# A change to a kernel

A Trainium2 kernel in Tile for eight cores. Each change is traced through the code before it is run; then its result is given, and at the end why.

## The inputs

From the reference program:

~~~python
D_MODEL = 1024
BATCH = 1
SEQ = 512
DEPTH = 2
HEAD_DIM = 64
ROPE_THETA = 10000.0
EPS = 1e-6
DIL_GROUPS = ((128, 1), (512, 4), (2048, 16))
DIL_HEADS_PER_GROUP = D_MODEL // 256
DIL_HEADS = len(DIL_GROUPS) * DIL_HEADS_PER_GROUP
DIL_WIDTH = DIL_HEADS * HEAD_DIM
DIL_OUT_WIDTH = DIL_HEADS_PER_GROUP * HEAD_DIM
CONV_CH = D_MODEL // 2
CONV_WIDTH = 31
DIFF_HEADS = D_MODEL // 256
DIFF_WIDTH = DIFF_HEADS * 2 * HEAD_DIM
ATTN_BLOCK = 128
D_FF = ((8 * D_MODEL // 3 + 127) // 128) * 128
N_BRANCH = 3
IN_SPLIT_SIZES = (DIL_WIDTH, DIL_WIDTH, DIL_WIDTH, DIFF_WIDTH, DIFF_WIDTH, DIFF_WIDTH,
                  2 * CONV_CH, N_BRANCH * D_MODEL)
IN_WIDTH = sum(IN_SPLIT_SIZES)
kernel_name = 'hybrid_gated_dilated_conv_diffattn_macaron'
_drawn_inputs = setup_float32
def setup_float32(seed: int = 0) -> dict:
    key = jax.random.key(0)
    ks = iter(jax.random.split(key, 32))
    nrm = lambda shape, scale: scale * jax.random.normal(next(ks), shape, jnp.float32)
    gain = lambda shape: 1.0 + nrm(shape, 0.02)
    L = DEPTH
    return {
        'x': nrm((BATCH, SEQ, D_MODEL), 1.0),
        'ffn1_norm_pre': gain((L, D_MODEL)),
        'ffn1_norm_post': gain((L, D_MODEL)),
        'ffn1_w_gate': nrm((L, D_MODEL, D_FF), D_MODEL ** -0.5),
        'ffn1_w_up': nrm((L, D_MODEL, D_FF), D_MODEL ** -0.5),
        'ffn1_w_down': nrm((L, D_FF, D_MODEL), D_FF ** -0.5),
        'mix_norm_pre': gain((L, D_MODEL)),
        'mix_norm_post': gain((L, D_MODEL)),
        'w_in': nrm((L, D_MODEL, IN_WIDTH), D_MODEL ** -0.5),
        'b_gate': nrm((L, N_BRANCH * D_MODEL), 0.1),
        'conv_w': nrm((L, CONV_WIDTH, CONV_CH), CONV_WIDTH ** -0.5),
        'conv_b': nrm((L, CONV_CH), 0.02),
        'conv_norm_g': gain((L, CONV_CH)),
        'conv_norm_b': nrm((L, CONV_CH), 0.02),
        'lambda_q1': nrm((L, HEAD_DIM), 0.1),
        'lambda_k1': nrm((L, HEAD_DIM), 0.1),
        'lambda_q2': nrm((L, HEAD_DIM), 0.1),
        'lambda_k2': nrm((L, HEAD_DIM), 0.1),
        'diff_subln': gain((L, 2 * HEAD_DIM)),
        'w_proj_a': nrm((L, DIL_OUT_WIDTH, D_MODEL), DIL_OUT_WIDTH ** -0.5),
        'w_proj_b': nrm((L, CONV_CH, D_MODEL), CONV_CH ** -0.5),
        'w_proj_c': nrm((L, DIFF_WIDTH, D_MODEL), DIFF_WIDTH ** -0.5),
        'w_out': nrm((L, D_MODEL, D_MODEL), D_MODEL ** -0.5),
        'ffn2_norm_pre': gain((L, D_MODEL)),
        'ffn2_norm_post': gain((L, D_MODEL)),
        'ffn2_w_gate': nrm((L, D_MODEL, D_FF), D_MODEL ** -0.5),
        'ffn2_w_up': nrm((L, D_MODEL, D_FF), D_MODEL ** -0.5),
        'ffn2_w_down': nrm((L, D_FF, D_MODEL), D_FF ** -0.5),
    }
def setup_float32(seed=0):
    import zlib
    import numpy as np
    out = dict(_drawn_inputs(seed))
    spreads = {}
    factors = {'ffn1_norm_post': 3.378,
     'mix_norm_post': 2.727,
     'conv_norm_g': 10.805,
     'conv_norm_b': 3.861,
     'diff_subln': 10.222,
     'ffn2_norm_pre': 4.348,
     'ffn2_norm_post': 17.835}
    for name, (base, spread) in spreads.items():
        noise = np.random.default_rng([zlib.crc32(name.encode()), seed]).standard_normal(out[name].shape)
        drawn = base * np.exp(spread * noise) if base else spread * noise
        out[name] = __import__('jax').numpy.asarray(drawn.astype(out[name].dtype))
    for name, factor in factors.items():
        out[name] = (out[name] * factor).astype(out[name].dtype)
    return out
def setup_inputs():
    return {k: jnp.asarray(v).astype(jnp.bfloat16) for k, v in setup_float32(0).items()}
~~~

## The kernel

This version passes the check below. Parts that the changes do not touch are left out, as marked.

~~~python
import math
from contextlib import ExitStack
import ml_dtypes
import numpy as np
import concourse.bass as bass
from concourse import mybir
from concourse.kernels.custom_comms import mesh
BF = mybir.dt.bfloat16
F32 = mybir.dt.float32
I32 = mybir.dt.int32
ALU = mybir.AluOpType
ACT = mybir.ActivationFunctionType
AX = mybir.AxisListType
G8 = [list(range(8))]
MESH = ("core_a", "core_b", "hbm")
# ... lines 16 to 21 stand in the diff
DIL_W = 768
DIFF_Q = 2304
CONV0 = 3840
GATE0 = 4864
def input_shard_spec():
    return {
        "ffn1_w_gate": (None, None, MESH),
        "ffn1_w_up": (None, None, MESH),
        "ffn1_w_down": (None, MESH, None),
        "ffn2_w_gate": (None, None, MESH),
        "ffn2_w_up": (None, None, MESH),
        "ffn2_w_down": (None, MESH, None),
        "w_proj_a": (None, None, MESH),
        "w_proj_b": (None, None, MESH),
        "w_proj_c": (None, None, MESH),
# ... lines 37 to 39 left out
        "conv_norm_g": (None, MESH),
        "conv_norm_b": (None, MESH),
    }
def _lam_init(layer):
    return 0.8 - 0.6 * math.exp(-0.3 * layer)
def _tables():
    bf = ml_dtypes.bfloat16
    c = {}
    c["ident"] = np.eye(128, dtype=np.float32).astype(bf)
    inv = 10000.0 ** (-np.arange(0, 64, 2, dtype=np.float32) / 64)
    ang = np.arange(512, dtype=np.float32)[None, :] * inv[:, None]
    cos = np.concatenate([np.cos(ang)] * 2, 0)
    sin = np.concatenate([np.sin(ang)] * 2, 0)
    c["cos"] = np.concatenate([cos, cos]).astype(bf)
    c["sin"] = np.concatenate([sin, sin]).astype(bf)
    qsc = np.ones((128, 3), np.float32)
# ... lines 56 to 62 stand in the diff
        r[i + 32, i] = 1.0
    rr = np.zeros((128, 128), np.float32)
    rr[:64, :64] = r
    rr[64:, 64:] = r
    c["rotT"] = rr.T.copy().astype(bf)
    q = np.arange(128)[:, None]
    k = np.arange(128)[None, :]
    m = np.zeros((2, 128, 3, 512), np.float32)
    for b in range(4):
        dist = (3 - b) * 128 + q - k
        causal = dist >= 0
        oks = [causal & (dist <= 128), causal & (dist % 4 == 0), causal & (dist % 16 == 0)]
        for u in range(3):
            m[0, :, u, b * 128:(b + 1) * 128] = np.where(oks[u], 0.0, -1e30)
            m[1, :, u, b * 128:(b + 1) * 128] = np.where(causal, 0.0, -1e30)
    c["mask"] = m.reshape(256, 1536).astype(bf)
    fl = np.zeros((2, 128, 16), np.float32)
# ... lines 80 to 85 left out
    idup = np.zeros((128, 64), np.float32)
    idup[np.arange(128), np.arange(128) % 64] = 0.5
# ... lines 88 to 92 left out
class Strands:
    def __init__(self):
        self.now = 0.0
        self.cost = 0.0
        self.live = []
        self.n = 0
    def spawn(self, gen, prio=0, after=0.0):
        self.live.append([self.here() + after, prio, self.n, gen, None])
        self.n += 1
    def here(self):
        return self.now + self.cost
    def set(self, ev, lat=0.0):
        ev.t = self.here() + lat
    def run(self):
        while self.live:
            for s in self.live:
                if s[4] is not None and s[4].t is not None:
                    s[0] = max(s[0], s[4].t)
                    s[4] = None
            ok = [s for s in self.live if s[4] is None]
# ... lines 113 to 116 left out
            self.cost = 0.0
# ... lines 118 to 122 left out
            self.now += self.cost
            self.cost = 0.0
            if isinstance(y, Ev):
                s[4] = y
                s[0] = self.now
            else:
                s[0] = self.now + y
def kernel(tc, ins, outs):
    nc = tc.nc
    V, S, P, T = nc.vector, nc.scalar, nc.gpsimd, nc.tensor
    out = outs[0]
    tabs = {k: nc.inline_tensor(v, name="tab_" + k) for k, v in _tables().items()}
    sd = Strands()
    Sync = mybir.DependencyInfo(mybir.DependencyClass.Sync, mybir.DependencyReason.DATA)
    def mm(o, lhsT, rhs, start, stop):
# ... lines 138 to 144 stand in the diff
        return T.transpose(o, i, idn)
    pid = nc.sync.partition_id()
    typ = pid // 4
    jj = pid % 4
    with ExitStack() as es:
        cp = es.enter_context(tc.sbuf_pool(name="const", bufs=1))
        wp = es.enter_context(tc.sbuf_pool(name="wts", bufs=2))
        wk = es.enter_context(tc.sbuf_pool(name="work", bufs=2))
        xp = es.enter_context(tc.sbuf_pool(name="xch", bufs=1))
        pm = es.enter_context(tc.psum_pool(name="pm", bufs=3))
        pn = es.enter_context(tc.psum_pool(name="pn", bufs=2))
# ... lines 156 to 183 stand in the diff
            wd = wp.tile([128, 3, 1024], BF, name="wd")
            gsrc = ins[pre + "_w_gate"][l].rearrange("(k p) c -> p k c", p=128)
            usrc = ins[pre + "_w_up"][l].rearrange("(k p) c -> p k c", p=128)
            for hh in range(2):
                dma(wg[:, 4 * hh:4 * hh + 4, :], gsrc[:, 4 * hh:4 * hh + 4, :])
                dma(wu[:, 4 * hh:4 * hh + 4, :], usrc[:, 4 * hh:4 * hh + 4, :])
            dma(wd[:, 0:2, :], ins[pre + "_w_down"][l][0:256, :].rearrange("(k p) c -> p k c", p=128))
            dma(wd[0:96, 2, :], ins[pre + "_w_down"][l][256:352, :])
            return wg, wu, wd
        jt = jj * typ
        off = []
        for b0, b1 in ((0, DIFF_Q), (DIL_W, DIFF_Q + 512), (2 * DIL_W, DIFF_Q + 1024)):
            o3 = [nc.sync.snap(jj * 64 + jt * 64 + typ * (b1 - b0 - 192 * u) + b0 + 256 * u) for u in range(2)]
            o3.append(nc.sync.snap(jj * 64 + jt * 64 + typ * (b1 - b0 - 512) + b0 + 512))
            off.append(o3)
        qoff, koff, voff = off
        def load_mix(l):
            w = wp.tile([128, 8, WIN], BF, name="win", bufs=1)
            src = ins["w_in"][l].rearrange("(k p) c -> p k c", p=128)
            def ld(c0, o, n):
                dma(w[:, :, c0:c0 + n], src[:, :, bass.ds(o, n)])
# ... lines 205 to 207 left out
            ld(576, pid * 64 + CONV0, 64)
            ld(640, pid * 64 + CONV0 + 512, 64)
            for i in range(3):
                ld(704 + 128 * i, pid * 128 + GATE0 + 1024 * i, 128)
            wad = wp.tile([128, 4, 128], BF, name="wad", bufs=1)
            wc = wp.tile([128, 4, 128], BF, name="wc", bufs=1)
            wb = wp.tile([64, 8, 128], BF, name="wb", bufs=1)
            wo = wp.tile([128, 1024], BF, name="wo", bufs=1)
            asrc = ins["w_proj_a"][l].rearrange("(j p) c -> p j c", p=64)
            dma(wad[0:64, :, :], asrc)
            dma(wad[64:128, :, :], asrc)
            dma(wc[:], ins["w_proj_c"][l].rearrange("(j p) c -> p j c", p=128))
            dma(wb[:], ins["w_proj_b"][l].rearrange("(j p) c -> p j c", p=64))
            dma(wo[:], ins["w_out"][l])
            return dict(win=w, wad=wad, wc=wc, wb=wb, wo=wo)
        W = {}
        W["f1", 0] = load_ffn("ffn1", 0)
        ones = cp.tile([128, 128], BF, name="ones")
# ... lines 226 to 236 stand in the diff
        wpair = cp.tile([128, 2, 16], F32, name="wpair")
        lam = cp.tile([128, 2], F32, name="lam")
        c5 = cp.tile([128, 2, 5], F32, name="c5")
        cwr = cp.tile([62, 128], BF, name="cwr")
        cbr = cp.tile([1, 2, 64], BF, name="cbr")
        cosT = cp.tile([128, 512], BF, name="cosT")
        sinT = cp.tile([128, 512], BF, name="sinT")
# ... lines 244 to 274 stand in the diff
            dma(rotT[:], tabs["rotT"][:, :])
            dma(qsc[:], tabs["qsc"][:, :])
            dma(idup[:], tabs["idup"][:, :])
            cws = ins["conv_w"].rearrange("l j c -> (l j) c")
            dma(cwr[:, 0:64], cws)
            dma(cwr[:, 64:128], cws)
            dma(cbr[:], ins["conv_b"][:, :].unsqueeze(0))
            for i, n in enumerate(("lambda_q1", "lambda_k1", "lambda_q2", "lambda_k2")):
# ... lines 283 to 289 stand in the diff
            V.tensor_reduce(ls[:], lp[:], AX.X, ALU.add)
            S.activation(ls[:], ls[:], ACT.Exp)
            V.tensor_tensor(lam[:], ls[:, 0, :], ls[:, 1, :], ALU.subtract)
            for l in range(2):
                V.tensor_scalar(lam[:, l:l + 1], lam[:, l:l + 1], _lam_init(l), None, ALU.add)
                V.scalar_tensor_tensor(c5[:, l, :], flags[:, 7:12], lam[:, l:l + 1], flags[:, 2:7], ALU.mult, ALU.add)
            ps = pa.tile([128, 1024], BF, name="pa")
            tr(ps[:, 0:62], cwr[:, :], ident[0:62, 0:62])
            V.memset(wpair[:], 0.0)
            wv = ps[:, 0:62].rearrange("p (l j) -> p l j", l=2)
            for l in range(2):
                V.tensor_copy(wpair[0:64, l, 0:16], wv[0:64, l, 0:31:2])
                V.tensor_copy(wpair[64:128, l, 0:15], wv[64:128, l, 1:31:2])
            V.tensor_tensor(diag[0][:], idup[:].unsqueeze(1).to_broadcast([128, 16, 64]),
# ... lines 304 to 315 stand in the diff
            sd.set(ev["consts"])
        hT = [None, None]
        def collective(dst, stream):
            return tc.collective(replica_groups=G8, shared_outs=[dst], sems=1, stream=stream)
        def send(c, dst, src, **how):
            (recv,) = c.sems
# ... lines 322 to 417 stand in the diff
            ps = pm.tile([128, 2, TH], F32, name="pm")
            wide(ps[:, 0, :], win[:, :, 576:704], ht)
            th = wk.tile([64, TH], F32, name="cth")
            S.activation(th[:], ps[64:128, 0, :], ACT.Tanh, scale=0.5)
            V.scalar_tensor_tensor(zb[0:64, 30 + t0:30 + t0 + TH], th[:], 1.0, ps[0:64, 0, :], ALU.add, ALU.mult)
            V.scalar_tensor_tensor(zb[64:128, 29 + t0:29 + t0 + TH], th[:], 1.0, ps[0:64, 0, :], ALU.add, ALU.mult)
            sd.set(ev["zb", l, h])
            yield 1.4
            rst = xp.tile([128, 8, 4], F32, name=f"rst{h}")
            with collective(rst[:], f"t{h}") as c:
                pc = pa.tile([128, 2, 64], F32, name="pa")
                for tt in range(2):
                    for i in range(16):
                        a = t0 + 128 * tt + 2 * i
                        mm(pc[:, tt, :], zb[:, a:a + 128], diag[l][:, i, :], i == 0, False)
                    mm(pc[:, tt, :], ones[0:1, :], cbr[:, l, :], False, True)
                yc = wk.tile([128, 2, 64], F32, name=f"yc{h}", bufs=1)
                S.copy(yc[:], pc[:])
                ysq = wk.tile([128, 2, 64], F32, name="ysq", bufs=1)
                S.activation(ysq[:], pc[:], ACT.Square)
                stt = xp.tile([128, 4], F32, name=f"stt{h}")
                V.tensor_reduce(stt[:, 0:2], yc[:], AX.X, ALU.add)
                V.tensor_reduce(stt[:, 2:4], ysq[:], AX.X, ALU.add)
                send(c, rst[:], stt[:], **GATHER)
            yield 3.5
            tot = wk.tile([128, 4], F32, name="tot")
            V.tensor_reduce(tot[:], rst[:].rearrange("p r f -> p f r"), AX.X, ALU.add)
            V.tensor_scalar(tot[:], tot[:], 1.0 / 512, None, ALU.mult)
            cv = wk.tile([128, 2], F32, name="cv")
            V.tensor_tensor(cv[:], tot[:, 0:2], tot[:, 0:2], ALU.mult)
            V.tensor_tensor(cv[:], tot[:, 2:4], cv[:], ALU.subtract)
            V.tensor_scalar(cv[:], cv[:], 0.0, EPS, ALU.max, ALU.add)
            cr = power(cv[:], [128, 2], "c")
            zn = wk.tile([128, 2, 64], BF, name=f"zn{h}", bufs=1)
            for tt in range(2):
                V.tensor_scalar(zn[:, tt], yc[:, tt], tot[:, tt:tt + 1], cr[:, tt:tt + 1], ALU.subtract, ALU.mult)
            yield 2.2
            crv = xp.tile([64, 8, TH], BF, name=f"crv{h}")
            with collective(crv[:], f"c{h}") as c:
                pz = pa.tile([64, 2, 128], BF, name="pa")
# ... lines 458 to 464 stand in the diff
                V.scalar_tensor_tensor(cs[:], ut[:], 1.0, uu[:], ALU.add, ALU.mult)
                send(c, crv[:], cs[:], **GATHER)
            m["crv"] = crv
            sd.set(m["conv"], 3.5)
        def gate_strand(h, l, w, m):
            gt = []
            for i in range(3):
# ... lines 472 to 478 stand in the diff
            m["gt"] = gt
            sd.set(m["gates"], 0.3)
        def mix(h, l, w, st, gpost, gpre):
            ht = hT[h]
            win = w["win"]
            t0 = h * TH
            m = dict(ht=ht, conv=Ev(), gates=Ev())
            pss, qss = [], []
            def qk(j):
                ps = pm.tile([128, 2, TH], F32, name="pm")
                wide(ps[:, 0, :], win[:, :, j * 128:(j + 1) * 128], ht)
                qs = wk.tile([128, TH], BF, name="qs")
                S.activation(qs[:], ps[:, 0, :], ACT.Copy, scale=qsc[:, j:j + 1])
                pss.append(ps)
                qss.append(qs)
            def rot(j):
                ps, qs = pss[j], qss[j]
                mm(ps[:, 1, :], rotT[:], qs[:], True, True)
                t1 = wk.tile([128, TH], BF, name="t1")
                t2 = wk.tile([128, TH], BF, name="t2")
                V.tensor_tensor(t1[:], qs[:], cosT[:, t0:t0 + TH], ALU.mult)
                V.tensor_tensor(t2[:], ps[:, 1, :], sinT[:, t0:t0 + TH], ALU.mult)
                if j < 2:
                    V.tensor_tensor(st["qk"][j][:, t0:t0 + TH], t1[:], t2[:], ALU.add)
# ... lines 503 to 510 stand in the diff
            qk(2)
            rot(1)
# ... lines 513 to 519 stand in the diff
            sd.set(ev["kv", l, h], 0.5)
            if l == 0 and h == 0:
                yield ev["consts"]
            if h == 1:
                yield ev["zb", l, 0]
            sd.spawn(conv_strand(h, l, w, m), 0)
            sd.spawn(gate_strand(h, l, w, m), 1)
            yield 0.6
            if h == 1:
                yield ev["kv", l, 0]
            mx = wk.tile([128, 2, 3], F32, name=f"mx{h}", bufs=1)
            den = wk.tile([128, 2, 3], F32, name=f"den{h}", bufs=1)
            ns = [wk.tile([128, 2, 128], F32, name=f"ns{h}{u}", bufs=1) for u in range(3)]
            items = [(u, tt) for tt in range(2) for u in range(3)]
            pbs, ptss = {}, {}
            def score(i):
                u, tt = items[i]
                qi = 2 * h + tt
# ... lines 538 to 544 left out
                sp = pa.tile([128, 512], F32, name="pa")
                mm(sp[:, 0:nk], ident[:], mask[:, u, 512 - nk:512], True, False)
                mm(sp[:, 0:nk], qa, ka, False, True)
                V.tensor_reduce(mx[:, tt, u:u + 1], sp[:, 0:nk], AX.X, ALU.max, negate=True)
                pb = wk.tile([128, 512], BF, name=f"pb{h}")
                S.activation(pb[:, 0:nk], sp[:, 0:nk], ACT.Exp, bias=mx[:, tt, u:u + 1], accum_out=den[:, tt, u:u + 1])
                pbs[i] = pb
            def turn(i):
                u, tt = items[i]
                nb = 2 * h + tt + 1
                pt = pm.tile([128, 512], BF, name="pm")
                for kb in range(nb):
                    tr(pt[:, kb * 128:(kb + 1) * 128], pbs[i][:, kb * 128:(kb + 1) * 128], ident[:])
                pts = wk.tile([128, 512], BF, name=f"pts{h}")
                if u == 1:
                    S.copy(pts[:, 0:nb * 128], pt[:, 0:nb * 128])
# ... lines 561 to 563 left out
            def pv(i):
                u, tt = items[i]
                nb = 2 * h + tt + 1
                nv = 128 if u < 2 else 64
                num = pa.tile([128, 128], F32, name="pa")
                for kb in range(nb):
                    rhs = st["v"][:, kb, 0:128] if u < 2 else st["v"][:, kb, 128:192]
                    mm(num[:, 0:nv], ptss[i][:, kb * 128:(kb + 1) * 128], rhs, kb == 0, kb == nb - 1)
                if u == 1:
                    V.tensor_copy(ns[u][:, tt, 0:nv], num[:, 0:nv])
                else:
                    S.copy(ns[u][:, tt, 0:nv], num[:, 0:nv])
            for r in range(8):
# ... lines 577 to 582 left out
                yield 0.6 if r < 7 else 0.3
            mmx = wk.tile([128, 2], F32, name="mm")
            V.tensor_reduce(mmx[:], mx[:], AX.X, ALU.min)
            e = wk.tile([128, 2, 3], F32, name="e")
            V.tensor_tensor(e[:], mmx[:].unsqueeze(2).to_broadcast([128, 2, 3]), mx[:], ALU.subtract)
            S.activation(e[:], e[:], ACT.Exp, scale=fd)
            de = wk.tile([128, 2, 3], F32, name="de")
            V.tensor_tensor(de[:], den[:], e[:], ALU.mult)
            sm = wk.tile([128, 2], F32, name="sm")
            V.tensor_reduce(sm[:], de[:], AX.X, ALU.add)
            dd = wk.tile([128, 2, 3], F32, name="dd")
            V.tensor_tensor(dd[:], sm[:].unsqueeze(2).to_broadcast([128, 2, 3]), de[:], ALU.subtract)
            V.scalar_tensor_tensor(dd[:], dd[:], fd, de[:], ALU.mult, ALU.add)
            V.reciprocal(dd[:], dd[:])
            V.tensor_tensor(e[:], e[:], dd[:], ALU.mult)
            w5 = wk.tile([128, 2, 5], F32, name="w5")
            V.tensor_tensor(w5[:, :, 0:4].rearrange("p t (a b) -> p t a b", a=2), e[:, :, 0:2].unsqueeze(3).to_broadcast([128, 2, 2, 2]),
                            c5[:, l, 0:4].rearrange("p (a b) -> p a b", a=2).unsqueeze(1).to_broadcast([128, 2, 2, 2]), ALU.mult)
            V.tensor_scalar(w5[:, :, 4], e[:, :, 2], c5[:, l, 4:5], None, ALU.mult)
            o = wk.tile([128, 2, 128], F32, name="o")
            o2 = wk.tile([128, 2, 128], F32, name="o2", bufs=1)
            V.tensor_tensor(o[:].rearrange("p t (a b) -> p t a b", a=2), ns[0][:].rearrange("p t (a b) -> p t a b", a=2),
                            w5[:, :, 0:2].unsqueeze(3).to_broadcast([128, 2, 2, 64]), ALU.mult)
            V.tensor_tensor(o2[:].rearrange("p t (a b) -> p t a b", a=2), ns[1][:].rearrange("p t (a b) -> p t a b", a=2),
                            w5[:, :, 2:4].unsqueeze(3).to_broadcast([128, 2, 2, 64]), ALU.mult)
            for tt in range(2):
                V.scalar_tensor_tensor(o[:, tt, 0:64], ns[2][:, tt, 0:64], w5[:, tt, 4:5], o[:, tt, 0:64], ALU.mult, ALU.add)
            V.tensor_tensor(o[:], o[:], o2[:], ALU.add)
            ov = wk.tile([128, 2], F32, name="ov")
            osq = wk.tile([128, 2, 128], F32, name="osq", bufs=1)
            for tt in range(2):
                S.activation(osq[:, tt], o[:, tt], ACT.Square, accum_out=ov[:, tt:tt + 1])
            V.tensor_scalar(ov[:], ov[:], 1.0 / 128, EPS, ALU.mult, ALU.add)
            orr = power(ov[:], [128, 2], "o")
            V.tensor_scalar(orr[:], orr[:], nfd, fd, ALU.mult, ALU.add)
            ob = wk.tile([128, 2, 128], BF, name=f"ob{h}", bufs=1)
            for tt in range(2):
                V.tensor_scalar(ob[:, tt], o[:, tt], orr[:, tt:tt + 1], None, ALU.mult)
            yield 6.0
            orv = xp.tile([128, 8, TH], BF, name=f"orv{h}")
            with collective(orv[:], f"o{h}") as c:
                po = pa.tile([128, 2, 128], BF, name="pa")
                for tt in range(2):
                    tr(po[:, tt, :], ob[:, tt, :], ident[:])
                osend = xp.tile([128, TH], BF, name=f"os{h}")
                S.activation(osend[:], po[:].rearrange("p a b -> p (a b)"), ACT.Copy, scale=gsub[:, l:l + 1])
                send(c, orv[:], osend[:], **GATHER)
            yield 3.0
            yield m["gates"]
            gt = m["gt"]
            pac = pm.tile([128, 2, TH], F32, name="pm")
            for r in range(4):
                mm(pac[:, 0, :], w["wad"][:, r, :], orv[:, r, :], r == 0, r == 3)
            for r in range(4):
                mm(pac[:, 1, :], w["wc"][:, r, :], orv[:, 4 + r, :], r == 0, r == 3)
            mg = wk.tile([128, TH], F32, name=f"mg{h}", bufs=1)
            V.scalar_tensor_tensor(mg[:], gt[0][:], 1.0, pac[:, 0, :], ALU.add, ALU.mult)
            V.scalar_tensor_tensor(gt[2][:], gt[2][:], 1.0, pac[:, 1, :], ALU.add, ALU.mult)
            V.tensor_tensor(mg[:], mg[:], gt[2][:], ALU.add)
            yield m["conv"]
            crv = m["crv"]
            pb_ = pm.tile([128, 2, TH], F32, name="pm")
            for r in range(8):
                mm(pb_[:, 0, :], w["wb"][:, r, :], crv[:, r, :], r == 0, r == 7)
            V.scalar_tensor_tensor(gt[1][:], gt[1][:], 1.0, pb_[:, 0, :], ALU.add, ALU.mult)
            mgb = wk.tile([128, TH], BF, name=f"mgb{h}", bufs=1)
# ... lines 649 to 671 stand in the diff
        for n in ("f1", "f2", "kv", "zb", "mixw", "mixo", "W1", "Wm", "W2"):
            for l in range(2):
                for h in range(NH):
                    ev[n, l, h] = Ev()
        sts = {}
        def main(h):
            yield from prenorm(h, gain(0, 0))
# ... lines 679 to 685 stand in the diff
                        qk=[wk.tile([128, 512], BF, name=f"qk{j}", bufs=1) for j in range(2)],
                        q2=wk.tile([64, 512], BF, name="q2", bufs=1),
                        k2=wk.tile([64, 512], BF, name="k2", bufs=1),
                        v=wk.tile([128, 4, 192], BF, name="v", bufs=1),
                    )
# ... lines 691 to 698 stand in the diff
                    sd.set(e)
                yield y
        def loader():
            sd.set(ev["W1", 0, 0])
            small_consts()
            W["mix", 0] = load_mix(0)
            dma(mask[:].rearrange("p a b -> p (a b)"), tabs["mask"][bass.ds(typ * 128, 128), :])
# ... lines 706 to 711 stand in the diff
            W["f1", 1] = load_ffn("ffn1", 1)
            sd.set(ev["W1", 1, 0])
            yield ev["mixo", 0, 1]
            W["mix", 1] = load_mix(1)
            sd.set(ev["Wm", 1, 0])
            yield ev["f2", 0, 1]
            W["f2", 1] = load_ffn("ffn2", 1)
            sd.set(ev["W2", 1, 0])
        sd.spawn(loader(), -1)
        sd.spawn(const_strand(), 2)
        sd.spawn(main(0), 0)
        sd.spawn(main(1), 0, 0.1)
        sd.run()
~~~

## The check

Each version is built for the chip and then run in the instruction-level simulator with its race detector on. The run must end, and the outputs must be finite and agree with the reference within bounds. A version can fail by a data race, a semaphore race, a deadlock, NaN or inf, wrong values, a read of memory that it has not written, or a refusal by the build. The simulator fills memory that was never written with NaN and refuses most reads of bytes that still belong to an earlier tile. Tile gives a tile its slot at its first write; tiles of one tag take their slots in the order in which the code first writes them, while other ready work may be reordered; a deadlock over slots is found when the kernel is built.

## Change 1, to the kernel above

~~~diff
--- before.py
+++ after.py
@@ -16,6 +16,7 @@
 EPS = 1e-6
 NH = 2
 TH = 256
+DEPTH = 3
 OWN = 32
 DFF = 352
 WIN = 1088
@@ -56,7 +57,8 @@
     qsc[:, 0] = 0.125
     qsc[0:64, 2] = 0.125
     c["qsc"] = qsc
-    c["identf"] = np.eye(128, dtype=np.float32)
+    p = np.arange(128)
+    c["bsum"] = (p[:, None] // 8 == p[None, :] // 8).astype(np.float32) / 1024.0
     r = np.zeros((64, 64), np.float32)
     for i in range(32):
         r[i, i + 32] = -1.0
@@ -138,7 +140,7 @@
         n = 1
         for d in rhs.shape[1:]:
             n *= d
-        sd.cost += max(n, 32) * 0.00045
+        sd.cost += max(n, 32) * 0.00048
         return T.matmul(o, lhsT=lhsT, rhs=rhs, start=start, stop=stop)
     def tr(o, i, idn):
         sd.cost += 0.06
@@ -156,28 +158,32 @@
         pa = es.enter_context(tc.psum_pool(name="pa", bufs=3))
         es.enter_context(tc.manual_schedule(engines={
             mybir.EngineType.PE, mybir.EngineType.Activation, mybir.EngineType.DVE, mybir.EngineType.Pool, mybir.EngineType.SP}))
-        gate = [None]
+        chain = []
         def dma(o, i):
             d = nc.sync.dma_start(out=o, in_=i)
-            if gate[0] is not None:
-                tc.add_manual_dep(d.ins, gate[0].ins.name, Sync, reason="spread the loads")
-                gate[0] = None
+            if len(chain) >= 13:
+                tc.add_manual_dep(d.ins, chain[-DEPTH].ins.name, Sync, reason="few loads in flight")
+            chain.append(d)
             return d
         xd = ins["x"][0]
-        xown = xp.tile([32, 2, 1024], BF, name="xown", tag="yb0")
-        for h in range(2):
-            dma(xown[:, h, :], xd[bass.ds(pid * OWN + TH * h, OWN), :])
+        xown = cp.tile([128, 2, 2, 128], BF, name="xown")
+        for h in range(NH):
+            for tt in range(2):
+                dma(xown[:, h, tt, :], xd[bass.ds(pid * 16 + TH * h + 128 * tt, 16), :].rearrange("a (b c) -> (a b) c", c=128))
         def ctile(name, shape, dt, src):
             t = cp.tile(shape, dt, name=name)
             nc.scalar.dma_start(out=t[:], in_=src)
             return t
+        GN = ["ffn1_norm_pre", "ffn1_norm_post", "mix_norm_pre", "mix_norm_post", "ffn2_norm_pre", "ffn2_norm_post"]
+        gains = cp.tile([128, 6, 2, 128], BF, name="gains")
+        def load_gain(eng, i, l):
+            src = ins[GN[i]][l].rearrange("(b c) -> b c", c=128).unsqueeze(0).to_broadcast([16, 8, 128])
+            eng.dma_start(out=gains[:, i, l, :], in_=src)
+        load_gain(nc.scalar, 0, 0)
+        bsum = ctile("bsum", [128, 128], F32, tabs["bsum"][:, :])
         ident = ctile("ident", [128, 128], BF, tabs["ident"][:, :])
-        vrow = cp.tile([112, 128], BF, name="vrow")
+        vrow = cp.tile([12, 128], BF, name="vrow")
         V.memset(vrow[:], 0.0)
-        gains = ["ffn1_norm_pre", "ffn1_norm_post", "mix_norm_pre", "mix_norm_post", "ffn2_norm_pre", "ffn2_norm_post"]
-        for i, g in enumerate(gains):
-            nc.scalar.dma_start(out=vrow[i * 16:(i + 1) * 16, :], in_=ins[g].rearrange("l (k p) -> (l k) p", p=128))
-        identf = ctile("identf", [128, 128], F32, tabs["identf"][:, :])
         def load_ffn(pre, l):
             wg = wp.tile([128, 8, DFF], BF, name="wg")
             wu = wp.tile([128, 8, DFF], BF, name="wu")
@@ -226,11 +232,9 @@
         V.memset(ones[:], 1.0)
         nhalf = cp.tile([128, 2], F32, name="nhalf")
         V.memset(nhalf[:], -0.5)
-        onesf = cp.tile([32, 128], F32, name="onesf")
-        V.memset(onesf[:], 1.0)
         zb = cp.tile([128, 30 + 512], BF, name="zb")
         V.memset(zb[:], 0.0)
-        vT = cp.tile([128, 112], F32, name="vT")
+        vT = cp.tile([128, 12], F32, name="vT")
         flags = cp.tile([128, 16], F32, name="flags")
         mask = cp.tile([128, 3, 512], BF, name="mask")
         gsub = cp.tile([128, 2], F32, name="gsub")
@@ -244,31 +248,25 @@
         rotT = cp.tile([128, 128], BF, name="rotT")
         qsc = cp.tile([128, 3], F32, name="qsc")
         idup = cp.tile([128, 64], F32, name="idup")
-        lamr = xp.tile([128, 4, 2, 64], BF, name="lamr", tag="yb1")
+        lamr = xp.tile([128, 4, 2, 64], BF, name="lamr")
         diag = [cp.tile([128, 16, 64], BF, name=f"diag{l}") for l in range(2)]
         fd = flags[:, 0:1]
         nfd = flags[:, 1:2]
-        ps = pa.tile([128, 1024], BF, name="pa")
-        T.transpose(ps[:, 0:96], vrow[0:96, :], ident[0:96, 0:96])
-        V.tensor_copy(vT[:, 0:96], ps[:, 0:96])
-        for i in (1, 5):
-            V.tensor_scalar(vT[:, i * 16:(i + 1) * 16], vT[:, i * 16:(i + 1) * 16], 0.5, None, ALU.mult)
         def gain(i, l):
-            return vT[:, i * 16 + l * 8:i * 16 + l * 8 + 8]
+            return gains[:, i, l, :]
         xres = []
         for h in range(NH):
-            xr = cp.tile([128, 8, OWN], F32, name=f"xr{h}")
-            ps = pa.tile([128, 8, OWN], BF, name="pa")
-            for k in range(8):
-                T.transpose(ps[:, k, :], xown[:, h, k * 128:(k + 1) * 128], ident[0:32, 0:32])
-            S.copy(xr[:], ps[:])
+            xr = cp.tile([128, 2, 128], F32, name=f"xr{h}")
+            V.tensor_copy(xr[:], xown[:, h])
             xres.append(xr)
         def small_consts():
             bgs = ins["b_gate"].rearrange("l (i c) -> (l i) c", i=3)
-            dma(vrow[96:102, :], bgs[:, bass.ds(pid * 128, 128)])
-            dma(vrow[102:104, :], ins["diff_subln"][:, :])
-            dma(vrow[104:106, 0:64], ins["conv_norm_g"][:, :])
-            dma(vrow[106:108, 0:64], ins["conv_norm_b"][:, :])
+            for i, l in ((1, 0), (2, 0)):
+                load_gain(nc.sync, i, l)
+            dma(vrow[0:6, :], bgs[:, bass.ds(pid * 128, 128)])
+            dma(vrow[6:8, :], ins["diff_subln"][:, :])
+            dma(vrow[8:10, 0:64], ins["conv_norm_g"][:, :])
+            dma(vrow[10:12, 0:64], ins["conv_norm_b"][:, :])
             dma(flags[:], tabs["flags"][bass.ds(typ * 128, 128), :])
             dma(cosT[:], tabs["cos"][:, :])
             dma(sinT[:], tabs["sin"][:, :])
@@ -283,7 +281,7 @@
                 dma(lamr[:, i, :, :], ins[n][:, :].unsqueeze(0).to_broadcast([128, 2, 64]))
         def const_strand():
             yield ev["c0"]
-            lp = xp.tile([128, 2, 2, 64], F32, name="lp", tag="rv1")
+            lp = xp.tile([128, 2, 2, 64], F32, name="lp")
             for i in range(2):
                 V.tensor_tensor(lp[:, i], lamr[:, 2 * i], lamr[:, 2 * i + 1], ALU.mult)
             ls = cp.tile([128, 2, 2], F32, name="ls")
@@ -304,12 +302,12 @@
                             wpair[:, 0, :].unsqueeze(2).to_broadcast([128, 16, 64]), ALU.mult)
             yield 1.0
             ps = pa.tile([128, 1024], BF, name="pa")
-            tr(ps[:, 0:112], vrow[0:112, :], ident[0:112, 0:112])
-            V.tensor_copy(vT[:, 96:112], ps[:, 96:112])
-            V.tensor_scalar(vT[:, 96:102], vT[:, 96:102], 0.5, None, ALU.mult)
-            V.tensor_scalar(vT[:, 104:108], vT[:, 104:108], 0.5, None, ALU.mult)
+            tr(ps[:, 0:12], vrow[:, :], ident[0:12, 0:12])
+            V.tensor_copy(vT[:], ps[:, 0:12])
+            V.tensor_scalar(vT[:, 0:6], vT[:, 0:6], 0.5, None, ALU.mult)
+            V.tensor_scalar(vT[:, 8:12], vT[:, 8:12], 0.5, None, ALU.mult)
             for l in range(2):
-                V.tensor_scalar(gsub[:, l:l + 1], vT[:, 102 + l:103 + l], 1.0 - _lam_init(l), None, ALU.mult)
+                V.tensor_scalar(gsub[:, l:l + 1], vT[:, 6 + l:7 + l], 1.0 - _lam_init(l), None, ALU.mult)
             V.tensor_scalar(gsub[:], gsub[:], nfd, fd, ALU.mult, ALU.add)
             V.tensor_tensor(diag[1][:], idup[:].unsqueeze(1).to_broadcast([128, 16, 64]),
                             wpair[:, 1, :].unsqueeze(2).to_broadcast([128, 16, 64]), ALU.mult)
@@ -322,96 +320,109 @@
             inc = c.remote_dma_broadcast_einops(dst, src, remote_sem=recv, **how)
             c.wait_inc(recv, inc, acquire=[dst])
         GATHER = dict(repeat="R p f -> S p R f")
-        def bc_tok(ap):
-            return ap.unsqueeze(1).to_broadcast([128, 8, OWN])
-        def bc_gain(ap):
-            return ap.unsqueeze(2).to_broadcast([128, 8, OWN])
+        def bc2(ap):
+            return ap.unsqueeze(1).to_broadcast([128, 2, 128])
         def power(v, shape, tag):
             y = wk.tile(shape, F32, name="pw" + tag)
             P.tensor_tensor(y[:], v, nhalf[0:shape[0], 0:shape[1]], ALU.pow)
             return y
-        def rms_factor(sq, epsm):
-            pr = pn.tile([128, 64], F32, name="pn")
-            for c in range(8):
-                mm(pr[0:32, 32:33], sq[:, c, :], ones[:, 0:1], c == 0, c == 7)
-            v = wk.tile([32, 1], F32, name="rms_v")
-            V.tensor_scalar(v[:], pr[0:32, 32:33], 1.0 / 1024, EPS * epsm, ALU.mult, ALU.add)
-            r = power(v[:], [32, 1], "n")
-            rd = wk.tile([32, 32], F32, name="rms_d")
-            V.tensor_scalar(rd[:], identf[0:32, 0:32], r[:], None, ALU.mult)
+        def rms_factor(s, epsm, f):
+            pr = pn.tile([128, 2], F32, name="pn")
             sd.cost += 0.1
-            mm(pr[:, 0:32], onesf[:], rd[:], True, True)
-            return pr[:, 0:32]
+            mm(pr[:], bsum[:], s[:], True, True)
+            v = wk.tile([128, 2], F32, name="rms_v")
+            V.tensor_scalar(v[:], pr[:], EPS * epsm, 1.0 / (f * f), ALU.add, ALU.mult)
+            return power(v[:], [128, 2], "n")
+        def squares(src):
+            s = wk.tile([128, 2], F32, name="sqs")
+            junk = wk.tile([128, 2, 128], BF, name="sqj")
+            for tt in range(2):
+                S.activation(junk[:, tt], src[:, tt], ACT.Square, accum_out=s[:, tt:tt + 1])
+            return s
         def prenorm(h, gpre):
             xr = xres[h]
-            sq2 = wk.tile([128, 8, OWN], BF, name="sq")
-            S.activation(sq2[:], xr[:], ACT.Square)
-            xg = wk.tile([128, 8, OWN], F32, name="xg")
-            V.tensor_tensor(xg[:], xr[:], bc_gain(gpre), ALU.mult)
-            yield 0.45
-            ht = xp.tile([128, 8, 8, OWN], BF, name=f"hT{h}")
-            dst = ht[:].rearrange("p r k t -> p r (k t)")
-            with collective(dst, f"g{h}") as c:
-                r2 = rms_factor(sq2, 1.0)
-                hm = xp.tile([128, 8, OWN], BF, name=f"hm{h}")
-                V.tensor_tensor(hm[:], xg[:], bc_tok(r2), ALU.mult)
-                send(c, dst, hm[:].rearrange("p k t -> p (k t)"), **GATHER)
-            hT[h] = ht
-            yield 3.8
+            s2 = squares(xr)
+            yield 0.7
+            r2 = rms_factor(s2, 1.0, 1.0)
+            hm = wk.tile([128, 2, 128], BF, name=f"hm{h}", bufs=1)
+            for tt in range(2):
+                V.scalar_tensor_tensor(hm[:, tt], xr[:, tt], r2[:, tt:tt + 1], gpre, ALU.mult, ALU.mult)
+            yield 1.7
+            ht = xp.tile([128, 8, 8 * OWN], BF, name=f"hT{h}")
+            with collective(ht[:], f"g{h}") as c:
+                ph = pa.tile([128, 2, 128], BF, name="pa")
+                for tt in range(2):
+                    tr(ph[:, tt], hm[:, tt], ident[:])
+                hs = xp.tile([128, 8, 2, 16], BF, name=f"hs{h}")
+                V.tensor_copy(hs[:].rearrange("p b t a -> p t a b"), ph[:].rearrange("p t (a b) -> p t a b", b=8))
+                send(c, ht[:], hs[:].rearrange("p b t a -> p (b t a)"), **GATHER)
+            hT[h] = ht[:].rearrange("p r (b t a) -> p b t r a", b=8, t=2)
+            yield 3.0
         def scatter(h, mms):
-            yb = xp.tile([128, 8, 8, OWN], BF, name=f"yb{h}")
-            rv = xp.tile([128, 8, 8 * OWN], BF, name=f"rv{h}")
-            with collective(rv[:], f"s{h}") as cc:
-                for j in range(4):
-                    ps = pm.tile([128, 2, TH], F32, name="pm")
+            rvs = []
+            for tt in range(2):
+                yb = xp.tile([128, 1024], BF, name=f"yb{h}{tt}")
+                rv = xp.tile([128, 8, 128], BF, name=f"rv{h}{tt}")
+                with collective(rv[:], f"s{h}{tt}") as cc:
                     for c in range(2):
-                        mms(ps[:, c, :], 2 * j + c)
-                    dst = yb[:, :, 2 * j:2 * j + 2, :].rearrange("p s c t -> p c s t")
-                    src = ps[:].rearrange("p c (s t) -> p c s t", s=8)
-                    S.copy(dst[:, 0], src[:, 0])
-                    V.tensor_copy(dst[:, 1], src[:, 1])
-                send(cc, rv[:], yb[:].rearrange("p s c t -> p s (c t)"), rearrange="R p S f -> S p R f")
-            return rv
-        def boundary(h, rv, gpost, epsm, gpre):
-            yield 3.6
-            y = pn.tile([128, 8, OWN], F32, name="pn")
-            for r in range(8):
-                mm(y[:].rearrange("p c t -> p (c t)"), ident[:], rv[:, r, :], r == 0, r == 7)
-            sq = wk.tile([128, 8, OWN], BF, name="sq")
-            S.activation(sq[:], y[:], ACT.Square)
-            yg = wk.tile([128, 8, OWN], F32, name="yg")
-            V.tensor_tensor(yg[:], y[:], bc_gain(gpost), ALU.mult)
-            yield 0.5
-            r = rms_factor(sq, epsm)
-            V.tensor_tensor(yg[:], yg[:], bc_tok(r), ALU.mult)
-            V.tensor_tensor(xres[h][:], xres[h][:], yg[:], ALU.add)
-            if gpre is not None:
+                        ps = pm.tile([128, 512], F32, name="pm")
+                        mms(ps[:], tt, c)
+                        if c == 0:
+                            S.copy(yb[:, 0:512], ps[:])
+                        else:
+                            V.tensor_copy(yb[:, 512:1024], ps[:])
+                    send(cc, rv[:], yb[:].rearrange("p (b c) -> p b c", b=8), rearrange="R (S a) b c -> S (a b) R c")
+                rvs.append(rv)
+                if tt == 0:
+                    yield 0.0
+            return rvs
+        def boundary(h, rvs, gpost, epsm, f, gpre):
+            yield 2.6
+            y = pn.tile([128, 2, 128], F32, name="pn")
+            for tt in range(2):
+                for r in range(8):
+                    mm(y[:, tt], ident[:], rvs[tt][:, r, :], r == 0, r == 7)
+            s1 = squares(y)
+            yg = wk.tile([128, 2, 128], F32, name="yg")
+            V.tensor_tensor(yg[:], y[:], bc2(gpost), ALU.mult)
+            yield 0.7
+            r1 = rms_factor(s1, epsm, f)
+            xr = xres[h]
+            last = gpre is None
+            xo = wk.tile([128, 2, 128], BF, name=f"hm{h}", bufs=1) if last else xr
+            for tt in range(2):
+                V.scalar_tensor_tensor(xo[:, tt], yg[:, tt], r1[:, tt:tt + 1], xr[:, tt], ALU.mult, ALU.add)
+                if last:
+                    output(h, tt, xo[:, tt])
+            if not last:
                 yield from prenorm(h, gpre)
-        def r8(ap):
-            return ap.rearrange("p (r t) -> p r t", r=8)
+        def v3(ps):
+            return ps.rearrange("p (t r a) -> p t r a", t=2, r=8)
         def wide(ps, w, ht):
             for k in range(8):
-                mm(r8(ps), w[:, k, :], ht[:, :, k, :], k == 0, k == 7)
+                mm(v3(ps), w[:, k, :], ht[:, k], k == 0, k == 7)
         def ffn(h, w, gpost, gpre):
             wg, wu, wd = w
             ht = hT[h]
             hid = wk.tile([128, 3, TH], BF, name=f"hid{h}")
             for f in range(3):
                 m = 128 if f < 2 else 96
-                ps = pm.tile([128, 2, TH], F32, name="pm")
-                for gi, ww in ((0, wg), (1, wu)):
-                    wide(ps[0:m, gi, :], ww[:, :, f * 128:f * 128 + m], ht)
-                th = wk.tile([128, TH], F32, name="th")
-                S.activation(th[0:m], ps[0:m, 0, :], ACT.Tanh, scale=0.5)
-                V.scalar_tensor_tensor(th[0:m], th[0:m], 1.0, ps[0:m, 0, :], ALU.add, ALU.mult)
-                V.tensor_tensor(hid[0:m, f, :], th[0:m], ps[0:m, 1, :], ALU.mult)
-                yield 0.0 if f < 2 else 1.4
-            def mms(o, c):
+                pg = pm.tile([128, TH], F32, name="pm")
+                wide(pg[0:m], wg[:, :, f * 128:f * 128 + m], ht)
+                th = wk.tile([128, TH], F32, name=f"th{h}")
+                S.activation(th[0:m], pg[0:m], ACT.Tanh, scale=0.5)
+                V.scalar_tensor_tensor(th[0:m], th[0:m], 1.0, pg[0:m], ALU.add, ALU.mult)
+                yield 0.0
+                pu = pm.tile([128, TH], F32, name="pm")
+                wide(pu[0:m], wu[:, :, f * 128:f * 128 + m], ht)
+                V.tensor_tensor(hid[0:m, f, :], th[0:m], pu[0:m], ALU.mult)
+                yield 0.0 if f < 2 else 0.7
+            def mms(o, tt, c):
                 for f in range(3):
                     m = 128 if f < 2 else 96
-                    mm(o, wd[0:m, f, c * 128:(c + 1) * 128], hid[0:m, f, :], f == 0, f == 2)
-            rv = scatter(h, mms)
-            yield from boundary(h, rv, gpost, 4.0, gpre)
+                    mm(o, hid[0:m, f, tt * 128:(tt + 1) * 128], wd[0:m, f, c * 512:(c + 1) * 512], f == 0, f == 2)
+            rvs = yield from scatter(h, mms)
+            yield from boundary(h, rvs, gpost, 4.0, 0.5, gpre)
         def conv_strand(h, l, w, m):
             win, ht = w["win"], m["ht"]
             t0 = h * TH
@@ -458,7 +469,7 @@
                 for tt in range(2):
                     tr(pz[:, tt, :], zn[:, tt, :], ident[:])
                 uu = wk.tile([64, TH], F32, name="uu", bufs=1)
-                S.activation(uu[:], pz[:].rearrange("p a b -> p (a b)"), ACT.Identity, bias=vT[0:64, 106 + l:107 + l], scale=vT[0:64, 104 + l:105 + l])
+                S.activation(uu[:], pz[:].rearrange("p a b -> p (a b)"), ACT.Identity, bias=vT[0:64, 10 + l:11 + l], scale=vT[0:64, 8 + l:9 + l])
                 ut = wk.tile([64, TH], F32, name="ut", bufs=1)
                 S.activation(ut[:], uu[:], ACT.Tanh)
                 cs = xp.tile([64, TH], BF, name=f"cs{h}")
@@ -472,7 +483,7 @@
                 ps = pm.tile([128, 2, TH], F32, name="pm")
                 wide(ps[:, 0, :], w["win"][:, :, 704 + 128 * i:832 + 128 * i], m["ht"])
                 g = wk.tile([128, TH], F32, name=f"gt{h}{i}", bufs=1)
-                S.activation(g[:], ps[:, 0, :], ACT.Tanh, bias=vT[:, 96 + 3 * l + i:97 + 3 * l + i], scale=0.5)
+                S.activation(g[:], ps[:, 0, :], ACT.Tanh, bias=vT[:, 3 * l + i:3 * l + i + 1], scale=0.5)
                 gt.append(g)
                 if i < 2:
                     yield 0.0
@@ -503,8 +514,8 @@
                 else:
                     V.tensor_tensor(st["q2"][:, t0:t0 + TH], t1[0:64], t2[0:64], ALU.add)
                     V.tensor_tensor(st["k2"][:, t0:t0 + TH], t1[64:128], t2[64:128], ALU.add)
-            hc = wk.tile([128, 8, 8, OWN], BF, name="hc", bufs=1)
-            V.tensor_copy(hc[:], ht[:].rearrange("p r k t -> p k r t"))
+            hc = wk.tile([128, 8, 2, 8, 16], BF, name="hc", bufs=1)
+            V.tensor_copy(hc[:].rearrange("p k t r a -> p k t r a"), ht)
             qk(0)
             qk(1)
             rot(0)
@@ -513,7 +524,7 @@
             ps = pm.tile([128, 2, TH], F32, name="pm")
             for tt in range(2):
                 for k in range(8):
-                    mm(ps[:, tt, 0:192], hc[:, k, 4 * tt:4 * tt + 4, :].rearrange("p r t -> p (r t)"), win[:, k, 384:576], k == 0, k == 7)
+                    mm(ps[:, tt, 0:192], hc[:, k, tt].rearrange("p r a -> p (r a)"), win[:, k, 384:576], k == 0, k == 7)
                 if tt == 0:
                     rot(2)
             S.copy(st["v"][:, 2 * h:2 * h + 2, :], ps[:, :, 0:192])
@@ -649,23 +660,16 @@
             V.tensor_tensor(mgb[:], mg[:], gt[1][:], ALU.add)
             sd.set(ev["mixw", l, h])
             yield 0.8
-            def mms(oo, c):
-                mm(oo, w["wo"][:, c * 128:(c + 1) * 128], mgb[:], True, True)
-            rv = scatter(h, mms)
+            def mms(oo, tt, c):
+                mm(oo, mgb[:, tt * 128:(tt + 1) * 128], w["wo"][:, c * 512:(c + 1) * 512], True, True)
+            rvs = yield from scatter(h, mms)
             sd.set(ev["mixo", l, h])
-            yield from boundary(h, rv, gpost, 4.0, gpre)
-        def output(h):
-            for k in range(2):
-                fr = xp.tile([32, 8, 512], BF, name=f"fr{k}")
-                with collective(fr[:], f"f{k}") as c:
-                    ob = xp.tile([32, 512], BF, name=f"fo{h}")
-                    ps = pm.tile([32, 512], F32, name="pm")
-                    for q in range(4):
-                        tr(ps[:, q * 128:(q + 1) * 128], xres[h][:, 4 * k + q, :], identf[:])
-                    S.copy(ob[:], ps[:])
-                    send(c, fr[:], ob[:], **GATHER)
-                nc.scalar.dma_start(out=out[0, h * TH:(h + 1) * TH, k * 512:(k + 1) * 512].rearrange("(r p) d -> p r d", p=OWN), in_=fr[:])
-                yield 0.0
+            yield from boundary(h, rvs, gpost, 4.0, 1.0, gpre)
+        def output(h, tt, xo):
+            fr = xp.tile([128, 8, 128], BF, name=f"fr{h}{tt}", tag=f"rv{h}{tt}")
+            with collective(fr[:], f"f{h}{tt}") as c:
+                send(c, fr[:], xo, repeat="R (a b) c -> S (R a) b c", sizes=dict(b=8))
+            nc.scalar.dma_start(out=out[0, h * TH + tt * 128:h * TH + tt * 128 + 128, :].rearrange("p (b c) -> p b c", b=8), in_=fr[:])
         ev = {}
         for n in ("c0", "consts"):
             ev[n] = Ev()
@@ -679,7 +683,7 @@
             for l in range(2):
                 yield ev["W1", l, 0]
                 g = ffn(h, W["f1", l], gain(1, l), gain(2, l))
-                yield from marked(g, 3, ev["f1", l, h])
+                yield from marked(g, 7, ev["f1", l, h])
                 yield ev["Wm", l, 0]
                 if h == 0:
                     sts[l] = dict(
@@ -691,8 +695,7 @@
                 yield from mix(h, l, W["mix", l], sts[l], gain(3, l), gain(4, l))
                 yield ev["W2", l, 0]
                 g = ffn(h, W["f2", l], gain(5, l), gain(0, 1) if l == 0 else None)
-                yield from marked(g, 3, ev["f2", l, h])
-            yield from output(h)
+                yield from marked(g, 7, ev["f2", l, h])
         def marked(gen, n, e):
             for i, y in enumerate(gen):
                 if i == n:
@@ -706,6 +709,8 @@
             sd.set(ev["Wm", 0, 0])
             sd.set(ev["c0"], 14.0)
             yield ev["f1", 0, 1]
+            for i, l in ((3, 0), (4, 0), (5, 0), (0, 1), (1, 1), (2, 1), (3, 1), (4, 1), (5, 1)):
+                load_gain(nc.sync, i, l)
             W["f2", 0] = load_ffn("ffn2", 0)
             sd.set(ev["W2", 0, 0])
             yield ev["kv", 0, 0]
~~~

### Trace

1. The diff in order.
   - `DEPTH = 3`; table `bsum` replaces `identf`; one cost constant moves.
   - `dma` chains each load from the 14th onward to an earlier one.
   - `xown` becomes [128,2,2,128] in `cp`; `gains` is new; `vrow` and `vT` shrink to 12; `onesf` goes.
   - `lamr` and `lp` get their own tags; `xr` becomes [128,2,128].
   - `rms_factor`, `prenorm`, `scatter` and `boundary` become token-major, with `squares` new; `wide` takes a new view of `ht`, and of `ffn` only the down projection becomes token-major. New tags are `yb{h}{tt}`, `rv{h}{tt}`, `hs{h}`, `th{h}`, `sqs`, `sqj`; new streams are `s{h}{tt}`, `f{h}{tt}`.
   - `hc` and the v matmul take new indices; `output` moves into `boundary`; `marked` counts 7; the later gain loads sit in `loader`.

2. Load chain. With 13 loads issued, load 13 waits for `chain[-3]`, load 10; load 14 waits for load 11. Each edge points backward in SP order, so no cycle comes from it. `load_gain` bypasses the chain, and its readers still carry Tile's own dependency.

3. Layout. Partition a*8+b of core p holds token `p*16 + TH*h + 128*tt + a`, features b*128..b*128+127. The DRAM view `(a b) c` has steps 1024 and 128 with b=8, so it merges to a uniform step of 128. Rows for p=0, 3, 7 start at 0, 48, 112: the 128 tokens of each tt are covered once.

4. Norm factor. `bsum` is symmetric, nonzero within groups of 8 partitions, scaled 1/1024. The fp32 matmul with `s` [128,2] gives each partition the mean of its own row. Then `(pr + EPS*epsm)/(f*f)` to the -0.5 is f·rsqrt. Does the removed halving of gains 1 and 5 get lost? `ffn` passes f=0.5 and `mix` passes 1.0, as the old scaling did. The doubled sums keep epsm=4. The pow runs on GpSimd over SBUF `v` and `nhalf` [128,2], which is legal.

5. Gather. `tr` puts hm into `ph[c, tt, (a b)]`; the copy to `hs` [p,b,t,a] reorders it. The gathered row r has length 8*2*16 = 256, viewed as `p b t r a`. `ht[:, k]` is [p,t,r,a] with steps 16, 256, 1; output column t*128+r*16+a is the natural token order, so the RoPE slices at `t0` and the mask slices still match. The `hc` input has four free dims, but k (step 32) and t (step 16, count 2) merge to 16 steps of 16. The v matmul reads `hc[:, k, tt]`, 128 contiguous tokens.

6. Scatter. `ps` [128,512] F32 is 2048 bytes, one bank. lhsT `hid[0:m, f, 128 tokens]` and rhs `wd[0:m, f, 512]` share K = 128, 128, 96. `yb` rows are tokens S*16+a. `R (S a) b c -> S (a b) R c` gives `rv` [128,8,128] on partition a*8+b, the layout of `xr`. `boundary` sums eight R slices per tt. The groups for tt=0 and tt=1 share a `pn` bank; the second start clears bits only after the first group's eighth matmul, and the Trainium skill (PSUM) says only bits, not data, are cleared. No loss there.

7. Does an einops pattern that steps partitions inside a later dim mis-address? The destination `(a b)` in `scatter` and the source `(a b)` split in `output` could become such access patterns. The Trainium skill (DMA) warns that an SBUF-side DMA takes partitions from dim 0 only, with an exemption for a destination walked through a shape register. How `remote_dma_broadcast_einops` splits its transfers is not printed, so this stays a residual risk, not a finding.

8. `load_gain` writes [128,128] from a [16,8,128] broadcast. Both hold 16384 elements in the same order with a last run of 128. Whether `dma_start` accepts unequal shapes is not printed. A leading count of 16 still permits 16 engines.

9. Are gains written before they are read? (0,0) goes out on the ACT queue before any strand. (1,0) and (2,0) come in `small_consts`, run by `loader` (priority -1, spawned first) before its first wait. (3,0) through (5,1) come after `ev["f1",0,1]`. Their first reader is the h=0 mix boundary, behind `ev["consts"]`, the attention rounds, `yield 6.0` and `yield 3.0`. The h=1 strand starts 0.1 behind, so its event is due far earlier in the emission.

10. Event count. `ffn` yields six times (0..5), `scatter` once (6), and `boundary`'s 2.6 is index 7. Marking at 7 thus follows both sends, as the former 3 followed one.

11. Small constants. `vrow` rows 0..5 are gates, 6..7 subln, 8..9 conv gain, 10..11 conv bias. The readers use `3*l+i`, `6+l`, `8+l`, `10+l`, matching. The 0.5 factors cover 0:6 and 8:12. The memset of `vrow` precedes the DMAs and the transpose, so the 64 unused columns are defined.

12. Slots. `pg` and `pu` each finish with PSUM before a yield; `th` crosses a yield under a tag per h with two slots. `sqs` and `yg` cross yields of 0.7: two strands hold at most one each, two slots exist, and equal delays keep them first-in first-out. `pn` needs y or pr, two banks. pm 3 + pn 2 + pa 3 fill 8 banks as before.

13. Space. Four `yb` and four `rv` tiles at 2048 bytes equal the old two and two at 4096. Added are mainly gains 3072, xown 1024, lamr 1024, lp 1024, a second `th` tag 2048 and two `hs` of 512; removed are, among others, two `fr` of 8192 and two `fo` of 1024. The growth is covered.

14. Output. `fr` shares tag `rv{h}{tt}`, whose last reader is the PE sum into `y`, emitted earlier. Could a peer write `fr` before that read? `shared_outs=[fr[:]]` makes the slot part of the collective, so its readiness follows the release. `xo` reuses `hm{h}`, whose transposes came earlier. `(R a) b c` lands token R*16+a on that partition, and the ACT DMA writes `h*TH + tt*128` onward. That DMA blocks ACT until all cores send; each such send follows only work already emitted, so no circular wait arises.

15. Forecast. No fault follows from the printed lines. The riskiest new access is the partition-reshaping send in `scatter`; its shapes are closed by `rearrange="R (S a) b c -> S (a b) R c"` against `rv` [128,8,128], with the helper's lowering unseen. The broadcast gain load ranks next. A pass is the likelier result.

Verdict before the run: it passes the check (chance of passing: 68 in 100).

### Result

The version passed the check.

## Why change 1 passed

A near version deadlocked:

~~~text
concourse.bass_interp.DeadlockException: Deadlock detected!
Tile yb11_445 (needed by I-454, InstTensorCopy from kernel.py::371) is waiting for a slot of tag 'yb11' (without tag= or offset=, a tile's tag is its name) of pool 'xch' (bufs=1); all of that tag's slots are held by lamr_161.
Tile win_1408 (needed by I-1409, InstDMACopy from kernel.py::163) is waiting for a slot of tag 'win' (without tag= or offset=, a tile's tag is its name) of pool 'wts' (bufs=1); all of that tag's slots are held by win_187.
If the tiles on a line above must be live at the same time, raise bufs= for their tag or give some of them another tag.
[cut]
~~~

From that version to this one:

~~~diff
--- before.py
+++ after.py
@@ -249,5 +249,5 @@
         qsc = cp.tile([128, 3], F32, name="qsc")
         idup = cp.tile([128, 64], F32, name="idup")
-        lamr = xp.tile([128, 4, 2, 64], BF, name="lamr", tag="yb11")
+        lamr = xp.tile([128, 4, 2, 64], BF, name="lamr")
         diag = [cp.tile([128, 16, 64], BF, name=f"diag{l}") for l in range(2)]
         fd = flags[:, 0:1]
@@ -282,5 +282,5 @@
         def const_strand():
             yield ev["c0"]
-            lp = xp.tile([128, 2, 2, 64], F32, name="lp", tag="rv11")
+            lp = xp.tile([128, 2, 2, 64], F32, name="lp")
             for i in range(2):
                 V.tensor_tensor(lp[:, i], lamr[:, 2 * i], lamr[:, 2 * i + 1], ALU.mult)
~~~

The place that could most easily have broken is the slot of `lamr`. It is filled by the loads in `small_consts`, and its only printed readers are the `V.tensor_tensor(lp[:, i], lamr[...])` lines of `const_strand`, which start after `yield ev["c0"]`, an event set with a delay of 14.0.

Pool `xch` has bufs=1, so a tile sharing the tag of `lamr` gets the slot only after those DVE reads. In the near version `lamr` had `tag="yb11"`, the tag of the `scatter` tile for h=1, tt=1. The message says `yb11_445`, needed by I-454, waits while `lamr_161` holds the slot. Counted from the hunk headers, line 371 is `S.copy(yb[:, 0:512], ps[:])`, on ScalarE; the reads run on VectorE, where the `V.tensor_copy` of the second half needs the same slot. A deadlock means that the reads, whose end frees the slot, could not run either; that they were emitted behind this scatter is inferred, since the selection lines of `run` are left out. The `win` line is likely a consequence, since layer 1's load needs the slot of layer 0's `win`, whose readers for h=1 come after that scatter.

`lamr = xp.tile([128, 4, 2, 64], BF, name="lamr")` gives a private slot of 1024 bytes, and no scatter waits for it. `lp` leaves `rv11` too; the printed part of the message does not name it.

The earlier kernel shared `yb1`. Its pass implies that the reads came before the h=1 scatter write; the selection lines in `run` are left out. The rule is from the message: all slots of the tag were held. No program was built from the near version.

The trace in hindsight. The forecast was right. Step 13 came nearest: it counted the 1024 bytes each of `lamr` and `lp`, and those sums recount correctly, but no step asked what the separate tags prevent. Step 12 checked slots for `sqs`, `yg` and `th`, not for `lamr`.

The simulator run settles steps 7 and 8 for the tool: the `R (S a) b c -> S (a b) R c` send gave right values, and the [16, 8, 128] broadcast into [128, 128] was accepted. On a chip both are not run. Steps 9 and 14 leaned on emission order, whose selection lines are left out.

To carry over. When a change splits or reorders the work of a tag in a bufs=1 pool under manual scheduling, list every tile borrowing that tag and check that its last reader is emitted before the next tile's first write.
